# Gated branch merge and second-stage modulation phase: accumulator assignment, modulation matmuls by column strips, and their semaphores

A Trainium2 kernel in raw Bass, reviewed for correctness before it was run.

## The reference

~~~python
import jax, jax.numpy as jnp
from jax import lax
import numpy as np
D_MODEL = 1024
BATCH = 1
SEQ = 1024
DEPTH = 1
DEC_BATCH = 8
DEC_SEQ = 8
PAST_LEN = 1024
PAGE_SIZE = 128
HG_HEADS = 4
HG_DK = 128
HG_DV = 128
HG_KW = HG_HEADS * HG_DK
HG_WIDTH = HG_HEADS * HG_DV
HG_CHUNK = 32
FOX_HEADS = 8
FOX_DH = 64
FOX_WIDTH = FOX_HEADS * FOX_DH
Q_BLOCK = 128
D_FF = 4 * D_MODEL
N_BRANCH = 2
N_MOD = 6
RMS_EPS = 1e-6
SPLIT_SIZES = (HG_KW, HG_KW, HG_WIDTH, HG_WIDTH, FOX_WIDTH, FOX_WIDTH, FOX_WIDTH, FOX_HEADS, N_BRANCH * D_MODEL)
IN_COLS = sum(SPLIT_SIZES)
SPLIT_IDX = [int(i) for i in np.cumsum(SPLIT_SIZES)[:-1]]
kernel_name = "hybrid_hgrn2_fox_adaln_step"
def rmsnorm(x, w):
    x32 = x.astype(jnp.float32)
    r = x32 * lax.rsqrt(jnp.mean(x32 * x32, axis=-1, keepdims=True) + RMS_EPS)
    return (r * w.astype(jnp.float32)).astype(x.dtype)
def hgrn_chunked(q, k, v, logf, s0):
    B, L, H, DK = q.shape
    DV = v.shape[-1]
    C = HG_CHUNK if L % HG_CHUNK == 0 else L
    n = L // C
    def to_chunks(a):
        return jnp.moveaxis(a.astype(jnp.float32).reshape(B, n, C, H, a.shape[-1]), 1, 0)
    causal = jnp.tril(jnp.ones((C, C), dtype=bool))
    def step(S, inp):
        qc, kc, vc, gc = inp
        b = jnp.cumsum(gc, axis=1)
        qt = qc * jnp.exp(b)
        kt = kc * jnp.exp(-b)
        a = jnp.where(causal, jnp.einsum('bthk,bshk->bhts', qt, kt), 0.0)
        o = jnp.einsum('bchk,bhkv->bchv', qt, S) + jnp.einsum('bhts,bshv->bthv', a, vc)
        bl = b[:, -1:]
        S = jnp.exp(bl[:, 0])[..., None] * S + jnp.einsum('bshk,bshv->bhkv', kc * jnp.exp(bl - b), vc)
        return S, o
    S, o = lax.scan(step, s0.astype(jnp.float32), (to_chunks(q), to_chunks(k), to_chunks(v), to_chunks(logf)))
    o = jnp.moveaxis(o, 0, 1).reshape(B, L, H, DV)
    return o.astype(v.dtype), S.astype(s0.dtype)
def fox_attend(q, k, v, dq, dk, q_pos, k_pos):
    B, Lq, H, Dh = q.shape
    bq = Q_BLOCK if Lq % Q_BLOCK == 0 else Lq
    nb = Lq // bq
    scale = Dh ** -0.5
    qs = jnp.moveaxis(q.reshape(B, nb, bq, H, Dh), 1, 0)
    dqs = jnp.moveaxis(dq.reshape(B, nb, bq, H), 1, 0)
    qps = q_pos.reshape(nb, bq)
    dk_t = jnp.transpose(dk, (0, 2, 1))[:, :, None, :]
    def blk(args):
        qb, dqb, qpb = args
        s = jnp.einsum('bqhd,bkhd->bhqk', qb, k, preferred_element_type=jnp.float32) * scale
        s = s + jnp.transpose(dqb, (0, 2, 1))[..., None] - dk_t
        mask = k_pos[None, :] <= qpb[:, None]
        s = jnp.where(mask, s, -jnp.inf)
        p = jax.nn.softmax(s, axis=-1)
        return jnp.einsum('bhqk,bkhd->bqhd', p.astype(v.dtype), v)
    o = lax.map(blk, (qs, dqs, qps))
    return jnp.moveaxis(o, 0, 1).reshape(B, Lq, H, Dh)
def token_mixer(h, lw, lb, s0, past):
    B, L, _ = h.shape
    hq, hf, hi, hg, fq, fk, fv, ff, mg = jnp.split(h @ lw['w_in'], SPLIT_IDX, axis=-1)
    hf32 = hf.astype(jnp.float32)
    f = lb + (1.0 - lb) * jax.nn.sigmoid(hf32)
    g_log = jnp.log(f)
    k_in = (1.0 - lb) * jax.nn.sigmoid(-hf32)
    q_h = hq.reshape(B, L, HG_HEADS, HG_DK) * (HG_DK ** -0.5)
    o_h, s_new = hgrn_chunked(q_h, k_in.reshape(B, L, HG_HEADS, HG_DK),
                              hi.reshape(B, L, HG_HEADS, HG_DV),
                              g_log.reshape(B, L, HG_HEADS, HG_DK), s0)
    o_h = rmsnorm(o_h, lw['hg_onorm']) * jax.nn.silu(hg.reshape(B, L, HG_HEADS, HG_DV))
    br_h = o_h.reshape(B, L, HG_WIDTH) @ lw['w_br_h']
    q_f = fq.reshape(B, L, FOX_HEADS, FOX_DH)
    k_f = fk.reshape(B, L, FOX_HEADS, FOX_DH)
    v_f = fv.reshape(B, L, FOX_HEADS, FOX_DH)
    logf = jax.nn.log_sigmoid(ff.astype(jnp.float32) + lw['fox_b_f'].astype(jnp.float32))
    if past is None:
        kk, vv, lf_all = k_f, v_f, logf
    else:
        pk, pv, plf = past
        kk = jnp.concatenate([pk, k_f], axis=1)
        vv = jnp.concatenate([pv, v_f], axis=1)
        lf_all = jnp.concatenate([plf.astype(jnp.float32), logf], axis=1)
    Lk = kk.shape[1]
    D = jnp.cumsum(lf_all, axis=1)
    k_pos = jnp.arange(Lk, dtype=jnp.int32)
    q_pos = k_pos[Lk - L:]
    o_f = fox_attend(q_f, kk, vv, D[:, Lk - L:], D, q_pos, k_pos)
    br_f = o_f.reshape(B, L, FOX_WIDTH) @ lw['w_br_f']
    g_h, g_f = jnp.split(jax.nn.sigmoid(mg), N_BRANCH, axis=-1)
    y = (g_h * br_h + g_f * br_f) @ lw['w_out']
    return y, (k_f, v_f, logf.astype(h.dtype), s_new)
def layer(x, c, lw, lb, s0, past):
    mod = (jax.nn.silu(c) @ lw['ada_w'] + lw['ada_b'])[:, None, :]
    sh1, sc1, gt1, sh2, sc2, gt2 = jnp.split(mod, N_MOD, axis=-1)
    h = rmsnorm(x, lw['n1_pre']) * (1.0 + sc1) + sh1
    y, new_state = token_mixer(h, lw, lb, s0, past)
    x = x + gt1 * rmsnorm(y, lw['n1_post'])
    h = rmsnorm(x, lw['n2_pre']) * (1.0 + sc2) + sh2
    u = jnp.square(jax.nn.relu(h @ lw['w_up'])) @ lw['w_down']
    x = x + gt2 * rmsnorm(u, lw['n2_post'])
    return x, new_state
def setup_inputs(seed: int = 0) -> dict:
    key = jax.random.key(seed)
    ks = jax.random.split(key, 32)
    f32 = jnp.float32
    def nrm(k, shape, scale):
        return jax.random.normal(k, shape, f32) * scale
    n_pages = PAST_LEN // PAGE_SIZE
    n_used = DEC_BATCH * n_pages
    n_phys = n_used + max(1, n_used // 4)
    page_table = jax.random.permutation(ks[0], n_phys)[:n_used].reshape(DEC_BATCH, n_pages).astype(jnp.int32)
    return {
        'x_prompt': nrm(ks[1], (BATCH, SEQ, D_MODEL), 1.0),
        'x_sample': nrm(ks[2], (DEC_BATCH, DEC_SEQ, D_MODEL), 1.0),
        'c_prompt': nrm(ks[3], (BATCH, D_MODEL), 1.0),
        'c_sample': nrm(ks[4], (DEC_BATCH, D_MODEL), 1.0),
        'cache_k': nrm(ks[5], (DEPTH, n_phys, PAGE_SIZE, FOX_HEADS, FOX_DH), 1.0),
        'cache_v': nrm(ks[6], (DEPTH, n_phys, PAGE_SIZE, FOX_HEADS, FOX_DH), 1.0),
        'cache_logf': jax.nn.log_sigmoid(2.0 + nrm(ks[7], (DEPTH, n_phys, PAGE_SIZE, FOX_HEADS), 1.0)),
        'state_hgrn': nrm(ks[8], (DEPTH, DEC_BATCH, HG_HEADS, HG_DK, HG_DV), 0.5),
        'page_table': page_table,
        'ada_w': nrm(ks[9], (DEPTH, D_MODEL, N_MOD * D_MODEL), 0.5 * D_MODEL ** -0.5),
        'ada_b': nrm(ks[10], (DEPTH, N_MOD * D_MODEL), 0.02),
        'norm_mix_pre': 1.0 + nrm(ks[11], (DEPTH, D_MODEL), 0.02),
        'norm_mix_post': 1.0 + nrm(ks[12], (DEPTH, D_MODEL), 0.02),
        'norm_mlp_pre': 1.0 + nrm(ks[13], (DEPTH, D_MODEL), 0.02),
        'norm_mlp_post': 1.0 + nrm(ks[14], (DEPTH, D_MODEL), 0.02),
        'w_in': nrm(ks[15], (DEPTH, D_MODEL, IN_COLS), D_MODEL ** -0.5),
        'hgrn_lower_bounds': nrm(ks[16], (DEPTH + 1, HG_KW), 0.1),
        'hgrn_onorm': 1.0 + nrm(ks[17], (DEPTH, HG_DV), 0.02),
        'fox_b_f': 2.0 + nrm(ks[18], (DEPTH, FOX_HEADS), 0.1),
        'w_br_h': nrm(ks[19], (DEPTH, HG_WIDTH, D_MODEL), HG_WIDTH ** -0.5),
        'w_br_f': nrm(ks[20], (DEPTH, FOX_WIDTH, D_MODEL), FOX_WIDTH ** -0.5),
        'w_out': nrm(ks[21], (DEPTH, D_MODEL, D_MODEL), D_MODEL ** -0.5),
        'w_mlp_up': nrm(ks[22], (DEPTH, D_MODEL, D_FF), D_MODEL ** -0.5),
        'w_mlp_down': nrm(ks[23], (DEPTH, D_FF, D_MODEL), D_FF ** -0.5),
    }
def reference(x_prompt, x_sample, c_prompt, c_sample, cache_k, cache_v, cache_logf, state_hgrn, page_table,
              ada_w, ada_b, norm_mix_pre, norm_mix_post, norm_mlp_pre, norm_mlp_post, w_in,
              hgrn_lower_bounds, hgrn_onorm, fox_b_f, w_br_h, w_br_f, w_out, w_mlp_up, w_mlp_down):
    lb_all = jnp.cumsum(jax.nn.softmax(hgrn_lower_bounds.astype(jnp.float32), axis=0), axis=0)
    n_dec, n_pages = page_table.shape
    yp, ys = x_prompt, x_sample
    kp_l, vp_l, lfp_l, sp_l, ks_l, vs_l, lfs_l, ss_l = [], [], [], [], [], [], [], []
    for l in range(DEPTH):
        lw = {'ada_w': ada_w[l], 'ada_b': ada_b[l], 'n1_pre': norm_mix_pre[l], 'n1_post': norm_mix_post[l],
              'n2_pre': norm_mlp_pre[l], 'n2_post': norm_mlp_post[l], 'w_in': w_in[l],
              'hg_onorm': hgrn_onorm[l], 'fox_b_f': fox_b_f[l], 'w_br_h': w_br_h[l], 'w_br_f': w_br_f[l],
              'w_out': w_out[l], 'w_up': w_mlp_up[l], 'w_down': w_mlp_down[l]}
        lb = lb_all[l]
        s0 = jnp.zeros((x_prompt.shape[0], HG_HEADS, HG_DK, HG_DV), x_prompt.dtype)
        yp, (kp, vp, lfp, sp) = layer(yp, c_prompt, lw, lb, s0, None)
        past_k = cache_k[l][page_table].reshape(n_dec, n_pages * PAGE_SIZE, FOX_HEADS, FOX_DH)
        past_v = cache_v[l][page_table].reshape(n_dec, n_pages * PAGE_SIZE, FOX_HEADS, FOX_DH)
        past_lf = cache_logf[l][page_table].reshape(n_dec, n_pages * PAGE_SIZE, FOX_HEADS)
        ys, (kss, vss, lfs, ss) = layer(ys, c_sample, lw, lb, state_hgrn[l], (past_k, past_v, past_lf))
        kp_l.append(kp); vp_l.append(vp); lfp_l.append(lfp); sp_l.append(sp)
        ks_l.append(kss); vs_l.append(vss); lfs_l.append(lfs); ss_l.append(ss)
    k_prompt = jnp.stack(kp_l)
    v_prompt = jnp.stack(vp_l)
    logf_prompt = jnp.stack(lfp_l)
    s_prompt = jnp.stack(sp_l)
    k_sample = jnp.stack(ks_l)
    v_sample = jnp.stack(vs_l)
    logf_sample = jnp.stack(lfs_l)
    s_sample = jnp.stack(ss_l)
    return (yp, ys, k_prompt, v_prompt, logf_prompt, s_prompt, k_sample, v_sample, logf_sample, s_sample)
_drawn_inputs = setup_inputs
def setup_inputs(seed=0):
    import zlib
    import numpy as np
    out = dict(_drawn_inputs(seed))
    spreads = {}
    factors = {'norm_mix_pre': 2.936,
     'norm_mix_post': 62.491,
     'norm_mlp_pre': 80.337,
     'norm_mlp_post': 113.319,
     'hgrn_onorm': 23.368,
     'cache_v': 2.953,
     'cache_logf': 64.0,
     'cache_k': 3.017}
    for name, (base, spread) in spreads.items():
        noise = np.random.default_rng([zlib.crc32(name.encode()), seed]).standard_normal(out[name].shape)
        drawn = base * np.exp(spread * noise) if base else spread * noise
        out[name] = __import__('jax').numpy.asarray(drawn.astype(out[name].dtype))
    for name, factor in factors.items():
        out[name] = (out[name] * factor).astype(out[name].dtype)
    return out
~~~

## The kernel before

This version passed the check below.

Parts that the change does not touch are left out, as marked.

~~~python
from contextlib import ExitStack
import concourse.bass as bass
from concourse import mybir
F32 = mybir.dt.float32
F32R = mybir.dt.float32r
BF16 = mybir.dt.bfloat16
I32 = mybir.dt.int32
ALU = mybir.AluOpType
ACT = mybir.ActivationFunctionType
AX = mybir.AxisListType.X
P = 128
NEG = -1e30
EPS = 1e-6
HG_CHUNK = 32
def build_layer(nc, x_prompt, x_sample, c_prompt, c_sample, cache_k, cache_v, cache_logf, state_hgrn, page_table,
                ada_w, ada_b, norm_mix_pre, norm_mix_post, norm_mlp_pre, norm_mlp_post, w_in, hgrn_lower_bounds,
                hgrn_onorm, fox_b_f, w_br_h, w_br_f, w_out, w_mlp_up, w_mlp_down,
                y_prompt, y_sample, k_prompt, v_prompt, logf_prompt, s_prompt, k_sample, v_sample, logf_sample,
                s_sample):
    _, L, D = x_prompt.shape
    NB, LS, _ = x_sample.shape
    TS = NB * LS
    T = L + TS
    KD = D // P
    NT = L // P
    _, NPHYS, PAGE, FH, DH = cache_k.shape
    NPG = page_table.shape[1]
    PAST = NPG * PAGE
    HH, DK, DV = state_hgrn.shape[2:]
    HW, FW = HH * DK, FH * DH
    FF = w_mlp_up.shape[2]
    NM = ada_w.shape[2] // P
    NC = 1 + NB
    G = FW // P
    CP = P // HG_CHUNK
    NCH = L // HG_CHUNK
    NM1 = 2 * KD
    MB = 512
    NMB = FF // MB
    UT = MB // P
    assert (L, D, TS, PAGE, DK, DV, DH, KD, G, HH) == (1024, 1024, 64, P, P, P, 64, 8, 4, 4)
    O_HQ, O_HF, O_HI, O_HG = 0, HW, 2 * HW, 3 * HW
    O_FQ, O_FK, O_FV = 4 * HW, 4 * HW + FW, 4 * HW + 2 * FW
    O_FF = O_FV + FW
    O_MG = O_FF + FH
# ... lines 46 to 48 left out
    NV = V_L1 + HH
    U_FF, U_FOX, U_HG = 0, 1, 1 + 3 * G
    U_MG = U_HG + 4 * HH
    U_OUT = U_MG + 2 * KD
    U_MLP = U_OUT + KD
# ... lines 54 to 69 left out
    x1_dram = nc.dram_tensor("x1_scratch", [P, KD, T], F32, kind="Internal").ap()
    with ExitStack() as ctx:
        def sb(name, shape, dt=F32):
            return ctx.enter_context(nc.sbuf_tensor(name, shape, dt))
        def sem(name):
            return ctx.enter_context(nc.semaphore(name))
# ... lines 76 to 109 left out
        with nc.sbuf_tensor("mix", [P, G + HH, T], F32) as mix:
            pass
        u_hi, u_lo = sb("u_hi", [P, UT, T], F32R), sb("u_lo", [P, UT, T], F32R)
        WORK = 16320
        with nc.sbuf_tensor("work_r", [P, WORK], F32R) as work_r:
            pass
        work = sb("work", [P, WORK])
        def cut_r(at, n, rows=P):
            assert at + n <= WORK
            return work_r[0:rows, at:at + n]
        def cut(at, *shape, rows=P):
            n = 1
            for s in shape:
# ... lines 123 to 130 left out
        psum = ctx.enter_context(nc.psum_tensor("psum", [P, 8 * 512], F32))
        def bank(i, a=0, b=512, rows=P):
            return psum[0:rows, 512 * i + a:512 * i + b]
        SIDE = (T - 512) // 2
        PIECES = [(0, SIDE), (SIDE, SIDE + 512), (SIDE + 512, T)]
        def acc(slot):
            return psum[:, 1536 * slot + 512 - SIDE:1536 * slot + 512 - SIDE + T]
        raw_landed = [sem("raw_landed0"), sem("raw_landed1")]
# ... lines 139 to 153 left out
                  "lf_new_moved", "d_ready"))
        tok_tr, tok_copied, new_stashed, kv_stored = map(sem, ("tok_tr", "tok_copied", "new_stashed", "kv_stored"))
        scores_ready, max_ready, probs_ready, rinv_ready, probs_tr, pt_copied, pv_done, o_copied = map(
            sem, ("scores_ready", "max_ready", "probs_ready", "rinv_ready", "probs_tr", "pt_copied", "pv_done",
                  "o_copied"))
        bias_zeroed, pick_set, r_spread, r_copied = map(sem, ("bias_zeroed", "pick_set", "r_spread", "r_copied"))
        sk_landed, sv_landed = [sem("sk_landed0"), sem("sk_landed1")], [sem("sv_landed0"), sem("sv_landed1")]
        sq_ready, sk_tr, sk_copied_dve, sk_copied_act, ss_ready, smax_ready, sexp_ready = map(
            sem, ("sq_ready", "sk_tr", "sk_copied_dve", "sk_copied_act", "ss_ready",
                  "smax_ready", "sexp_ready"))
        sp_tr, spt_ready, spt_high, spv_half, spv_done, so_copied, so_tr = map(
            sem, ("sp_tr", "spt_ready", "spt_high", "spv_half", "spv_done", "so_copied", "so_tr"))
        sig_ready, f_ready, g_ready, b_ready, eb_ready, hg_ops, hv_tr, hv_copied, hkd_tr, hkd_copied = map(
            sem, ("sig_ready", "f_ready", "g_ready", "b_ready", "eb_ready", "hg_ops", "hv_tr", "hv_copied", "hkd_tr",
                  "hkd_copied"))
        a_ready, a_masked, ds_ready, s_ready, ho_ready, ho_copied, hss_ready, hms_ready, hrstd, hn_ready = map(
            sem, ("a_ready", "a_masked", "ds_ready", "s_ready", "ho_ready", "ho_copied", "hss_ready", "hms_ready",
                  "hrstd", "hn_ready"))
        ho_tr, ho_mixed, s0_landed, state_stored, sds_ready, s_new_ready, masked_ready = map(
            sem, ("ho_tr", "ho_mixed", "s0_landed", "state_stored", "sds_ready", "s_new_ready", "masked_ready"))
        br_landed = [sem("br_landed0"), sem("br_landed1")]
        br_ready, br_read, br_added, ada_rest_landed, ada_rest_ready, ada_rest_read = map(
            sem, ("br_ready", "br_read", "br_added", "ada_rest_landed", "ada_rest_ready", "ada_rest_read"))
        y_sq, ss_tr, ms_ready, rstd_ready, rb_ready, rb_copied, x1_ready, x1_stored, xT_ready = map(
            sem, ("y_sq", "ss_tr", "ms_ready", "rstd_ready", "rb_ready", "rb_copied", "x1_ready", "x1_stored",
                  "xT_ready"))
        h2_scaled, h2_raw, h2_split, sq_zeroed, hg_zeroed, down_half, ones_set, v_spread = map(
            sem, ("h2_scaled", "h2_raw", "h2_split", "sq_zeroed", "hg_zeroed", "down_half", "ones_set", "v_spread"))
        relu_ready, u_hi_ready, u_lo_ready, down_copied, down_free = map(
            sem, ("relu_ready", "u_hi_ready", "u_lo_ready", "down_copied", "down_free"))
        fin_ready, fin_tr, fin_copied, stored = map(sem, ("fin_ready", "fin_tr", "fin_copied", "stored"))
        x1_back = sem("x1_back")
        fin_stored = [sem("fin_stored0"), sem("fin_stored1")]
        x1_sq, fin_sq, merged_split, x_again_landed = map(
            sem, ("x1_sq", "fin_sq", "merged_split", "x_again_landed"))
        order = ("pe", "act", "dve", "pool")
        passed = {e: sem(f"waits_passed_{e}") for e in order + ("sp",)}
# ... lines 191 to 199 left out
        def split_hi(act, n, slot, landed):
            act.wait_ge(raw_landed[slot], landed)
            if not (isinstance(n, int) and n < 2):
                act.wait_ge(unit_done, n - 1)
            nc.scalar.activation(w_hi[:, slot, :], w_raw[:, slot, :], ACT.Copy).then_inc(w_hi_ready, 1)
        def split_lo(dve, n, slot):
            dve.wait_ge(w_hi_ready, n + 1)
            nc.vector.tensor_sub(w_lo[:, slot, :], w_raw[:, slot, :], w_hi[:, slot, :].bitcast(F32))\
                .then_inc(w_lo_ready, 1)
        def number(base, per, it, j):
            return base + j + per * it, (base + j) % 2, 16 * ((base + j) // 2 + 1) + 16 * (per // 2) * it
        def channel_tile(slot, acc_slot, k):
            out = acc(acc_slot)
            wh, wl = (w[:, slot, P * k:P * k + P] for w in (w_hi, w_lo))
# ... lines 214 to 217 left out
            return last
        def project(pe, n, slot, acc_no=None, acc_slot=None, acc_free=False, parts_ready=None):
            acc_no, acc_slot = (n, slot) if acc_no is None else (acc_no, acc_slot)
            pe.wait_ge(w_lo_ready, n + 1)
            pe.wait_ge(w_hi_ready, n + 1)
            if not (acc_free or (isinstance(n, int) and n < 2)):
                pe.wait_ge(acc_read, acc_no - 1)
            for k in range(KD):
                if parts_ready:
                    sem_of, before = parts_ready
                    pe.wait_ge(sem_of, before + k + 1)
                last = channel_tile(slot, acc_slot, k)
            last.then_inc(unit_done, 1)
        ada_ring = [cut(4096 * i, 4096) for i in range(3)]
        xs_tile = cut(12288, 1024, rows=TS)
# ... lines 233 to 265 left out
        ring = hg_at + 3456
        states = [cut(ring + P * i, P) for i in range(8)]
        a_mask = [cut(ring + 1024, P), cut(ring + 1152, P)]
        a_mask_s = cut(ring + 1280, TS, rows=TS)
        s_states = cut(ring + 1344, NB, DV)
        kd_by_b = cut(ring + 2368, NB, DK, rows=TS)
        q_by_b_room = cut(ring + 3392, NB * (TS + LS))
        q_by_b = q_by_b_room[:, 0:NB * TS].rearrange("p (b t) -> p b t", t=TS)
        q_by_b_own = q_by_b_room.rearrange("p (b t) -> p b t", t=TS + LS)[:, :, 0:LS]
        h_ms = cut(ring + 3392 + 576, NT + 1)
        merged = cut(0, KD, T)
        br_raw = [cut(KD * T, 1024), cut(KD * T + 1024, 1024)]
        ada_raw = cut(KD * T + 2048 + 3 * T, 1024)
        gate_h, gate_f, br_tmp = (cut(KD * T + 2048 + T * i, T) for i in range(3))
        yT = cut(0, KD, T)
        rb = cut(KD * T, T)
        sq = [cut(KD * T + T, T), cut(KD * T + 2 * T, T)]
        t1 = [cut(KD * T + 3 * T, T), cut(KD * T + 4 * T, T)]
        xs_again = cut(KD * T + 5 * T, 1024, rows=TS)
        relu = [cut(KD * T, T), cut(KD * T + T, T)]
        usq = cut(KD * T + 2 * T, T)
        down = [cut(KD * T + 3 * T, T), cut(KD * T + 4 * T, T)]
        x1_all = h_hi[:, :, :].bitcast(F32)
        out_tok = [cut(KD * T + 5 * T, NT + 1, P), cut(KD * T + T, NT + 1, P)]
        BR_BANK = (6, 7, 6, 6, 7, 6)
        ssq = {1: t1[1], 2: t1[1], 3: cut(KD * T + 5 * T, T)}
        def score_span(a):
            n = P * (a // 2 + 1)
            return 1024 * (a % 2) + (0 if n <= 512 else 512 - n // 2), n
        def by_batch(ap):
            return ap.rearrange("p (b l) -> p b l", l=LS)
        def per_batch(v, d):
            return v[:, d, 1:NC].unsqueeze(2).broadcast_to([P, NB, LS])
        block = ctx.enter_context(nc.Block())
        @block.sync
        def _(sp):
            def rows(at, n, src):
                sp.dma_start(vec_rows[at:at + n, :], src).then_inc(vecs_landed, 16)
            rows(V_AB, NM, ada_b[0].rearrange("(k p) -> k p", p=P))
            rows(V_N1, KD, norm_mix_pre[0].rearrange("(k p) -> k p", p=P))
# ... lines 306 to 314 left out
            for i in range(3):
                sp.dma_start(ada_ring[i].rearrange("p (k n) -> p k n", n=512), ada_v[:, :, 512 * i:512 * i + 512])\
                    .then_inc(ada_landed[i], 16)
            sp.wait_ge(ada_used, 1)
            sp.dma_start(ada_ring[0].rearrange("p (k n) -> p k n", n=512), ada_v[:, :, 3 * 512:4 * 512])\
                .then_inc(ada_landed[0], 16)
            def load(n, slot, src, width=P):
                if not (isinstance(n, int) and n < 2):
                    sp.wait_ge(w_lo_ready, n - 1)
                    if not isinstance(n, int):
                        past_waits(sp, "sp")
# ... lines 326 to 328 left out
            for g in range(G):
                for j, off in enumerate((O_FK, O_FQ, O_FV)):
                    n, slot, _ = number(U_FOX, 0, 0, 3 * g + j)
                    load(n, slot, w_in_v[:, :, off + P * g:off + P * g + P])
            def load_heads(first, last):
                for i in range(first, last):
                    h, off = i // 4, (O_HF, O_HQ, O_HI, O_HG)[i % 4]
                    load(U_HG + i, (U_HG + i) % 2, w_in_v[:, :, off + P * h:off + P * h + P])
            def load_pages(page, dst, src, landed, part):
                for t in range(NPG // 2 * part, NPG // 2 * part + NPG // 2):
                    sp.dma_start(dst[:, t, :], src[bass.ds(page[t], 1), :, :].rearrange("a p n -> p (a n)"))\
# ... lines 340 to 398 left out
        def _(pool):
# ... lines 400 to 512 left out
            with pool.Fori(0, HH) as h:
                pool.dma_start(s_states, state_hgrn[0, :, bass.ds(h, 1), :, :].rearrange("b a k v -> k b (a v)"))\
                    .then_inc(s0_landed, 16)
                pool.wait_ge(hv_copied, h + 1)
                for t in range(NT):
                    if t >= 2:
# ... lines 519 to 530 left out
                past_waits(pool, "pool")
                pool.dma_start(s_sample[0, :, bass.ds(h, 1), :, :].rearrange("b a k v -> k b (a v)"), s_states)\
                    .then_inc(state_stored, 16)
                pool.wait_ge(state_stored, 32 * h + 32)
                pool.sem_inc(states_free, 1)
            phase_end(pool, "pool", 5)
            def load_br(d, slot):
                v = br_raw[slot].rearrange("p (k n) -> p k n", n=P)
                pool.dma_start(v[:, 0:HH, :], w_bh_v[:, :, bass.ds(d * P, P)]).then_inc(br_landed[slot], 16)
                pool.dma_start(v[:, HH:HH + G, :], w_bf_v[:, :, bass.ds(d * P, P)]).then_inc(br_landed[slot], 16)
            load_br(0, 0)
            load_br(1, 1)
            for m in range(NM - NM1):
                if m:
                    pool.wait_ge(ada_used, NM1 // 4 + m)
                pool.dma_start(ada_raw.rearrange("p (k n) -> p k n", n=P),
                               ada_v[:, :, P * (NM1 + m):P * (NM1 + m) + P]).then_inc(ada_rest_landed, 16)
                if m % 4 == 3 and m // 4 < KD - 2:
                    pool.wait_ge(br_ready, 6 * (m // 4) + 6)
                    load_br(m // 4 + 2, m // 4 % 2)
            phase_end(pool, "pool", 6)
            pool.memset(ssq[1], 0.0)
            pool.drain()
            pool.sem_inc(sq_free, 2)
            for t in range(NT):
                pool.dma_start(xall[:, t, :], xp_v[:, t, :]).then_inc(x_again_landed, 16)
            pool.dma_start(xs_again, xs_v).then_inc(x_again_landed, 16)
            def rstd(k):
                pool.wait_ge(ms_ready, k)
                nc.gpsimd.tensor_tensor(stat[:, :], stat[:, :], half[:, :], ALU.pow).then_inc(rstd_ready, 1)
            def add_squares(k, squares, ready, count):
                pool.wait_ge(ready, count)
# ... lines 563 to 582 left out
            with pool.Fori(0, NMB - 1) as it:
                for j in range(KD):
                    add_down(it, j)
            pool.wait_ge(unit_done, U_MLP + 2 * UT * (NMB - 1) + UT)
            pool.dma_start(x1_all, x1_dram).then_inc(x1_back, 16)
            pool.drain()
# ... lines 589 to 591 left out
        def _(act):
# ... lines 593 to 599 left out
            act.wait_ge(vecs_tr, 1)
            ACTIVATE(vec[:, :], bank(6, 0, NV), ACT.Copy).then_inc(vecs_copied, 1)
            ACTIVATE(c_act[:, :], bank(7, 0, NC * KD), ACT.Silu).then_inc(c_ready, 1)
            act.wait_ge(x_landed, 16 * NT)
            act.wait_ge(xs_landed, 16)
# ... lines 605 to 690 left out
            def sample(b, last=False):
# ... lines 692 to 696 left out
                act.wait_ge(sp_tr, b + 1)
                ACTIVATE(sPT[:, 4:8, :].rearrange("p a b -> p (a b)"), bank(6), ACT.Copy).then_inc(spt_high, 1)
            odd_keys(0)
            with act.Fori(0, NB - 1) as b:
# ... lines 701 to 703 left out
            with act.Fori(0, HH) as h:
                hi(U_HG, 4, h, 1)
                act.wait_ge(unit_done, 4 * h + (U_HG + 1))
                a0 = acc(U_HG % 2)
                ACTIVATE(hK, a0, ACT.Sigmoid, scale=-1.0)
                ACTIVATE(hF, a0, ACT.Sigmoid)
                act.drain().then_inc(acc_read, 1)
                hi(U_HG, 4, h, 2)
                act.wait_ge(unit_done, 4 * h + (U_HG + 2))
                ACTIVATE(hQ, acc((U_HG + 1) % 2), ACT.Copy, scale=float(DK) ** -0.5).then_inc(acc_read, 1)
                act.wait_ge(f_ready, h + 1)
                ACTIVATE(hF, hF, ACT.Ln).then_inc(g_ready, 1)
                hi(U_HG, 4, h, 3)
                act.wait_ge(unit_done, 4 * h + (U_HG + 3))
                ACTIVATE(hV, acc(U_HG % 2), ACT.Copy).then_inc(acc_read, 1)
                act.wait_ge(b_ready, h + 1)
                ACTIVATE(hE, hB, ACT.Exp)
                ACTIVATE(hN, hB, ACT.Exp, scale=-1.0)
                act.drain().then_inc(eb_ready, 1)
                hi(U_HG, 4, h, 4)
                act.wait_ge(unit_done, 4 * h + (U_HG + 4))
                ACTIVATE(hS, acc((U_HG + 1) % 2), ACT.Silu).then_inc(acc_read, 1)
                for t in range(NT + 1):
                    r = P if t < NT else TS
                    act.wait_ge(ho_ready, (NT + 1) * h + t + 1)
                    ACTIVATE(h_otok[0:r, t, :], bank(4 + t % 2 if t < NT else 6, 0, P, rows=r), ACT.Copy).then_inc(ho_copied, 1)
                    act.drain()
                    ACTIVATE(hF[0:r, P * (t % 2):P * (t % 2) + P], h_otok[0:r, t, :],
                             ACT.Square, accum_out=h_ms[0:r, t:t + 1])
                act.drain().then_inc(hss_ready, 1)
            phase_end(act, "act", 5)
            with act.Fori(0, KD // 2) as it:
                for dd in range(2):
                    for j, dst in enumerate((gate_h, gate_f)):
                        hi(U_MG, 4, it, 2 * dd + j + 1)
                        n, slot, _ = number(U_MG, 4, it, 2 * dd + j)
                        act.wait_ge(unit_done, n + 1)
                        ACTIVATE(dst, acc(slot), ACT.Sigmoid).then_inc(acc_read, 1)
                    act.wait_ge(br_added, 2 * it + dd + 1)
            for d in range(KD):
                ACTIVATE(h_hi[:, d, :], merged[:, d, :], ACT.Copy).then_inc(h_raw, 1)
            phase_end(act, "act", 6)
            with act.Fori(0, KD // 2) as it:
                for j in range(2):
                    hi(U_OUT, 2, it, j + 1)
                    n, slot, _ = number(U_OUT, 2, it, j)
                    act.wait_ge(unit_done, n + 1)
                    act.wait_ge(sq_free, 2 * it + j + 1)
                    ACTIVATE(sq[j], acc(slot), ACT.Square)
                    ACTIVATE(yT[:, bass.ds(2 * it + j, 1), :].rearrange("p a b -> p (a b)"), acc(slot), ACT.Copy)
                    act.drain().then_inc(acc_read, 1)
            def norm_rows(k):
                act.wait_ge(rb_ready, k)
                ACTIVATE(rb, psum[:, 0:T], ACT.Copy).then_inc(rb_copied, 1)
            norm_rows(1)
            for d in range(KD):
                act.wait_ge(x1_ready, d + 1)
                act.dma_start(x1_dram[:, d, :], yT[:, d, :]).then_inc(x1_stored, 16)
                act.wait_ge(sq_free, KD + (d if d else 1))
                ACTIVATE(sq[d % 2], yT[:, d, :], ACT.Square).then_inc(x1_sq, 1)
            norm_rows(2)
            for d in range(KD):
                act.wait_ge(h2_scaled, d + 1)
                ACTIVATE(h_hi[:, d, 0:L], t1[d % 2][:, 0:L], ACT.Identity, bias=mod[:, 3 * KD + d, 0:1])
                act.drain().then_inc(h2_raw, 1)
            act.wait_ge(x1_stored, 16 * KD)
            phase_end(act, "act", 7)
            def squares(d):
# ... lines 772 to 775 left out
            def mlp_block(it, last=False):
                for j in range(UT):
                    hi(U_MLP, 2 * UT, it, j + 1)
                    n, slot, _ = number(U_MLP, 2 * UT, it, j)
                    act.wait_ge(unit_done, n + 1)
                    ACTIVATE(relu[j % 2], acc((U_MLP + j) % 2), ACT.Relu).then_inc(acc_read, 1)
                    act.drain().then_inc(relu_ready, 1)
                    ACTIVATE(u_hi[:, j, :], relu[j % 2], ACT.Square).then_inc(u_hi_ready, 1)
                for j in range(UT):
# ... lines 785 to 787 left out
                    for i in range(2):
                        act.wait_ge(*((down_half, UT * it + j + 1), (unit_done, n + 1))[i])
                        act.wait_ge(down_free, KD * it + (2 * j + i + 1))
                        ACTIVATE(down[i], acc((U_MLP + i) % 2), ACT.Copy).then_inc(acc_read, 1)
                        act.drain().then_inc(down_copied, 1)
                    if last and j >= 1:
# ... lines 794 to 812 left out
        def _(dve):
# ... lines 814 to 999 left out
            def head(h, last=False):
# ... lines 1001 to 1029 left out
                v.tensor_copy(h_kdtok[0:TS, NT, :], bank(2, 0, P, rows=TS))
                dve.drain().then_inc(hkd_copied, 1)
                v.tensor_tensor(kd_by_b, h_kdtok[0:TS, NT, :].unsqueeze(1).broadcast_to([TS, NB, DK]),
                                batch_mask[:, :].unsqueeze(2).broadcast_to([TS, NB, DK]), ALU.mult)
# ... lines 1034 to 1062 left out
                dve.wait_ge(hss_ready, h + 1)
                v.tensor_scalar(h_ms, h_ms, 1.0 / DV, EPS, ALU.mult, ALU.add).then_inc(hms_ready, 1)
                dve.wait_ge(hrstd, h + 1)
                v.tensor_tensor(h_otok[:, 0:NT, :], h_otok[:, 0:NT, :],
# ... lines 1067 to 1069 left out
                if not last:
                    lo(U_HG, 4, h, 5)
                mixed_head = mix[:, bass.ds(h + G, 1), :].rearrange("p a b -> p (a b)")
                for i, (a, b, src) in enumerate(((L, T, bank(2, 0, TS)), (0, L, psum[:, 3072:3072 + L]))):
                    dve.wait_ge(ho_tr, 2 * h + i + 1)
                    v.scalar_tensor_tensor(mixed_head[:, a:b], src, vec[:, V_ON:V_ON + 1], hS[:, a:b], ALU.mult,
                                           ALU.mult).then_inc(ho_mixed, 1)
            lo(U_HG, 4, 0, 1)
            with dve.Fori(0, HH - 1) as h:
                head(h)
            head(HH - 1, last=True)
            phase_end(dve, "dve", 5)
            with dve.Fori(0, KD // 2) as it:
                for dd in range(2):
                    d = 2 * it + dd
                    def ada_tile(m):
                        dve.wait_ge(ada_used, 8 * it + (NM1 // 4 + 4 * dd + m + 1))
                        at = 8 * it + (NM1 + 4 * dd + m)
                        v.tensor_tensor(mod[:, bass.ds(at, 1), :].rearrange("p a c -> p (a c)"),
                                        bank((6, 7, 7, 7)[m], 0, NC), vec[:, bass.ds(at, 1)].broadcast_to([P, NC]),
                                        ALU.add).then_inc(ada_rest_read, 1)
                    def branch(first):
                        for i in range(first, first + 3):
                            a, b = PIECES[i % 3]
                            dve.wait_ge(br_ready, 6 * d + i + 1)
                            v.tensor_mul(dst[:, a:b] if i < 3 else br_tmp[:, a:b], bank(BR_BANK[i], 0, b - a),
                                         (gate_h if i < 3 else gate_f)[:, a:b]).then_inc(br_read, 1)
                    lo(U_MG, 4, it, 2 * dd + 1)
                    ada_tile(0)
                    lo(U_MG, 4, it, 2 * dd + 2)
                    ada_tile(1)
                    dve.wait_ge(acc_read, 4 * it + (U_MG + 2 * dd + 2))
                    dst = merged[:, bass.ds(d, 1), :].rearrange("p a b -> p (a b)")
                    branch(0)
                    ada_tile(2)
                    branch(3)
                    ada_tile(3)
                    dve.drain()
                    v.tensor_add(dst, dst, br_tmp)
                    dve.drain().then_inc(br_added, 1)
            for d in range(KD):
                dve.wait_ge(h_raw, 2 * KD + d + 1)
                v.tensor_sub(h_lo[:, d, :], merged[:, d, :], h_hi[:, d, :].bitcast(F32)).then_inc(merged_split, 1)
            phase_end(dve, "dve", 6)
            times_norm(post1, 2, V_P1, False)
            times_norm(pre2, 4, V_N2, True)
            times_norm(post2, 5, V_P2, False)
            dve.drain()
            def mean_square(k):
                dve.wait_ge(ss_tr, k)
                for a, b, r in ((0, NT, P), (NT, NT + 1, TS)):
                    s = stat[0:r, a:b]
                    v.tensor_scalar(s, bank(6, a, b, rows=r), 1.0 / D, EPS, ALU.mult, ALU.add)
                    dve.drain()
                    v.scalar_tensor_tensor(s, bank(6, 16 + a, 16 + b, rows=r), 1.0 / D, s, ALU.mult, ALU.add)
                dve.drain().then_inc(ms_ready, 1)
            def scaled(dst, y, m, d):
                v.scalar_tensor_tensor(dst[:, 0:L], y[:, 0:L], m[:, d, 0:1], rb[:, 0:L], ALU.mult, ALU.mult)
                dve.drain()
            y_s = yT[:, :, L:T]
            h2_s = sq[0][:, 0:KD * TS].rearrange("p (d t) -> p d t", t=TS)
            def samples_with(dst, src, m, op):
                v.tensor_tensor(dst.rearrange("p d (b l) -> p d b l", l=LS), src.rearrange("p d (b l) -> p d b l", l=LS),
                                m[:, :, 1:NC].unsqueeze(3).broadcast_to([P, KD, NB, LS]), op)
                dve.drain()
            def samples_by_rms(dst):
                v.tensor_tensor(dst, dst, rb[:, L:T].unsqueeze(1).broadcast_to([P, KD, TS]), ALU.mult)
                dve.drain()
# ... lines 1138 to 1141 left out
            samples_with(y_s, y_s, post1, ALU.mult)
            dve.wait_ge(rb_copied, 1)
            samples_by_rms(y_s)
            dve.wait_ge(xT_ready, 1)
            v.tensor_tensor(y_s, y_s, bank(7).rearrange("p (d t) -> p d t", t=TS), ALU.add)
            for d in range(KD):
                scaled(t1[0], yT[:, d, :], post1, d)
                dve.wait_ge(xT_ready, d + 2)
                v.tensor_add(yT[:, d, 0:L], t1[0][:, 0:L], psum[:, 1536 * (d % 2):1536 * (d % 2) + L])
                dve.drain().then_inc(x1_ready, 1)
            mean_square(2)
            samples_with(h2_s, y_s, pre2, ALU.mult)
            dve.wait_ge(rb_copied, 2)
            samples_by_rms(h2_s)
            samples_with(h2_s, h2_s, mod[:, 3 * KD:4 * KD, :], ALU.add)
# ... lines 1157 to 1214 left out
        def _(pe):
# ... lines 1216 to 1417 left out
            def head(h, last_one=False):
# ... lines 1419 to 1432 left out
                for t in range(NT + 1):
                    if t < NT:
                        cols = slice(P * t, P * t + P)
                        if t >= 2:
                            pe.wait_ge(a_masked, (NT + 1) * h + t - 1)
                        mm(bank(2 + t % 2, 0, P), hN[:, cols], hQ[:, cols], start=True, stop=True).then_inc(a_ready, 1)
                        if t >= 2:
                            pe.wait_ge(s_ready, NCH * h + CP * (t - 1))
# ... lines 1441 to 1444 left out
                    if e >= 0:
# ... lines 1446 to 1457 left out
                        last.then_inc(ho_ready, 1)
                mm(bank(2, 0, TS, rows=TS), hN[:, L:T], hQ[:, L:T], start=True, stop=True).then_inc(a_ready, 1)
                pe.wait_ge(masked_ready, h + 1)
                pe.wait_ge(s_ready, NCH * h + NCH)
# ... lines 1462 to 1476 left out
                pe.wait_ge(hn_ready, h + 1)
                past_waits(pe, "pe")
                tr(bank(2, 0, TS), h_otok[0:TS, NT, :], ident[0:TS, 0:TS]).then_inc(ho_tr, 1)
                for t in range(NT):
                    last = tr(psum[:, 3072 + P * t:3072 + P * t + P], h_otok[:, t, :], ident[:, :])
                last.then_inc(ho_tr, 1)
                pe.wait_ge(ho_mixed, 2 * h + 1)
            project(pe, U_HG, U_HG % 2)
            with pe.Fori(0, HH - 1) as h:
                head(h)
            head(HH - 1, last_one=True)
            phase_end(pe, "pe", 5)
            with pe.Fori(0, KD // 2) as it:
                for dd in range(2):
                    d = 2 * it + dd
                    def ada_tile(m, gate_after):
                        pe.wait_ge(ada_rest_landed, 64 * d + (16 * m + 16))
                        pe.wait_ge(*gate_after)
                        w = ada_raw.rearrange("p (k n) -> p k n", n=P)
                        for k in range(KD):
                            last = mm(bank((6, 7, 7, 7)[m], 0, NC), w[:, k, :], c_cols[:, k, :], start=(k == 0),
                                      stop=(k == KD - 1))
                        last.then_inc(ada_used, 1)
                    def branch(first):
                        for i in range(first, first + 3):
                            a, b = PIECES[i % 3]
                            if i in (0, 1):
                                pe.wait_ge(ada_rest_read, 4 * d + i + 1)
                            elif i == 4:
                                pe.wait_ge(ada_rest_read, 4 * d + 3)
                            else:
                                pe.wait_ge(br_read, 6 * d + {2: 1, 3: 3, 5: 4}[i])
                            for k in range(4):
                                kw = k if i < 3 else HH + k
                                km = G + k if i < 3 else k
                                last = mm(bank(BR_BANK[i], 0, b - a), w_br[:, kw, :], mix[:, km, a:b], start=(k == 0),
                                          stop=(k == 3))
                            last.then_inc(br_ready, 1)
                    w_br = br_raw[dd].rearrange("p (k n) -> p k n", n=P)
                    n, slot, _ = number(U_MG, 4, it, 2 * dd)
                    project(pe, n, slot)
                    ada_tile(0, (consts_ready, 1))
                    n, slot, _ = number(U_MG, 4, it, 2 * dd + 1)
                    project(pe, n, slot)
                    ada_tile(1, (consts_ready, 1))
                    pe.wait_ge(br_landed[dd], 32 * it + 32)
                    branch(0)
                    ada_tile(2, (br_read, 6 * d + 2))
                    branch(3)
                    ada_tile(3, (br_read, 6 * d + 5))
                    pe.wait_ge(ada_rest_read, 4 * d + 4)
                    pe.wait_ge(br_read, 6 * d + 6)
            phase_end(pe, "pe", 6, wait=False)
            def norm_rows(k, last_squares):
                for i, (squares, ready, count) in enumerate((
                        (ssq[k], sq_free, 1 + KD * k - (k - 1)),
                        ((relu if k == 3 else sq)[(KD - 1) % 2],) + last_squares)):
                    pe.wait_ge(ready, count)
                    for t in range(NT + 1):
                        r = P if t < NT else TS
                        last = mm(bank(6, 16 * i + t, 16 * i + t + 1, rows=r), squares[:, P * t:P * t + r],
                                  ones[:, 0:1], start=True, stop=True)
                last.then_inc(ss_tr, 1)
                pe.wait_ge(rstd_ready, k)
                for t in range(NT + 1):
                    r = P if t < NT else TS
                    last = mm(psum[:, P * t:P * t + r], stat[0:r, t:t + 1].broadcast_to([r, P]), ident[0:r, 0:r],
                              start=True, stop=True)
                last.then_inc(rb_ready, 1)
            n, slot, _ = number(U_OUT, 0, 0, 0)
            project(pe, n, slot, parts_ready=(merged_split, 0))
# ... lines 1548 to 1556 left out
            for d in range(KD):
                last = tr(bank(7, TS * d, TS * d + TS), xs_again[:, P * d:P * d + P], ident[0:TS, 0:TS])
            last.then_inc(xT_ready, 1)
            norm_rows(1, (acc_read, U_OUT + KD))
            pe.wait_ge(rb_copied, 1)
            for d in range(KD):
                if d >= 2:
                    pe.wait_ge(x1_ready, d - 1)
                base = 1536 * (d % 2)
                for t in range(NT):
                    last = tr(psum[:, base + P * t:base + P * t + P], xall[:, t, P * d:P * d + P], ident[:, :])
                last.then_inc(xT_ready, 1)
            pe.wait_ge(x1_ready, KD)
            norm_rows(2, (x1_sq, KD))
            pe.wait_ge(rb_copied, 2)
            phase_end(pe, "pe", 7, wait=False)
            def mlp_block(it, last=False):
# ... lines 1574 to 1577 left out
                for j in range(UT):
                    n, slot, _ = number(U_MLP, 2 * UT, it, UT + j)
                    pe.wait_ge(w_hi_ready, n + 1)
                    pe.wait_ge(w_lo_ready, n + 1)
                    for i in range(2):
# ... lines 1583 to 1610 left out
_INS = ['x_prompt', 'x_sample', 'c_prompt', 'c_sample', 'cache_k', 'cache_v', 'cache_logf', 'state_hgrn', 'page_table',
        'ada_w', 'ada_b', 'norm_mix_pre', 'norm_mix_post', 'norm_mlp_pre', 'norm_mlp_post', 'w_in',
        'hgrn_lower_bounds', 'hgrn_onorm', 'fox_b_f', 'w_br_h', 'w_br_f', 'w_out', 'w_mlp_up', 'w_mlp_down']
def kernel(**inputs):
# ... lines 1615 to 1624 left out
    for name in _INS:
        a = _np.ascontiguousarray(inputs[name])
        arrays[f"in_{name}"] = a
        args.append(nc.dram_tensor(f"in_{name}", a.shape, _mybir.dt.from_np(a.dtype), kind="ExternalInput").ap())
    for i, shape in enumerate(outs):
        args.append(nc.dram_tensor(f"out_{i}", tuple(shape), F32, kind="ExternalOutput").ap())
# ... lines 1631 to 1634 left out
~~~

## The change

The phase that gates and merges the two branches is rearranged so that both gate projections use accumulator 0 and both branch products use the whole of accumulator 1. Each branch is then gated by one wide VectorE multiply instead of three pieces in banks 6 and 7. The remaining 32 modulation tiles are computed with a zero-padded 32-column `c_wide` as the stationary operand and the streamed `ada_w` rows as the moving operand. Four column strips fill bank 6, and the result is copied, transposed into bank 7 and added to the bias four tiles at a time. `ada_w` is double-buffered, with one landing semaphore per buffer, and its matmuls are interleaved into the gate projections.

~~~diff
--- before.py
+++ after.py
@@ -162,21 +162,22 @@
             sem, ("sq_ready", "sk_tr", "sk_copied_dve", "sk_copied_act", "ss_ready",
                   "smax_ready", "sexp_ready"))
         sp_tr, spt_ready, spt_high, spv_half, spv_done, so_copied, so_tr = map(
             sem, ("sp_tr", "spt_ready", "spt_high", "spv_half", "spv_done", "so_copied", "so_tr"))
-        sig_ready, f_ready, g_ready, b_ready, eb_ready, hg_ops, hv_tr, hv_copied, hkd_tr, hkd_copied = map(
-            sem, ("sig_ready", "f_ready", "g_ready", "b_ready", "eb_ready", "hg_ops", "hv_tr", "hv_copied", "hkd_tr",
+        f_ready, g_ready, b_ready, eb_ready, hg_ops, hv_tr, hv_copied, hkd_tr, hkd_copied = map(
+            sem, ("f_ready", "g_ready", "b_ready", "eb_ready", "hg_ops", "hv_tr", "hv_copied", "hkd_tr",
                   "hkd_copied"))
         a_ready, a_masked, ds_ready, s_ready, ho_ready, ho_copied, hss_ready, hms_ready, hrstd, hn_ready = map(
             sem, ("a_ready", "a_masked", "ds_ready", "s_ready", "ho_ready", "ho_copied", "hss_ready", "hms_ready",
                   "hrstd", "hn_ready"))
         ho_tr, ho_mixed, s0_landed, state_stored, sds_ready, s_new_ready, masked_ready = map(
             sem, ("ho_tr", "ho_mixed", "s0_landed", "state_stored", "sds_ready", "s_new_ready", "masked_ready"))
         br_landed = [sem("br_landed0"), sem("br_landed1")]
-        br_ready, br_read, br_added, ada_rest_landed, ada_rest_ready, ada_rest_read = map(
-            sem, ("br_ready", "br_read", "br_added", "ada_rest_landed", "ada_rest_ready", "ada_rest_read"))
-        y_sq, ss_tr, ms_ready, rstd_ready, rb_ready, rb_copied, x1_ready, x1_stored, xT_ready = map(
-            sem, ("y_sq", "ss_tr", "ms_ready", "rstd_ready", "rb_ready", "rb_copied", "x1_ready", "x1_stored",
+        br_ready, br_read, br_added, mod_copied, mod_tr, mod_added, c_spread = map(
+            sem, ("br_ready", "br_read", "br_added", "mod_copied", "mod_tr", "mod_added", "c_spread"))
+        ada_rest_landed = [sem("ada_rest_landed0"), sem("ada_rest_landed1")]
+        ss_tr, ms_ready, rstd_ready, rb_ready, rb_copied, x1_ready, x1_stored, xT_ready = map(
+            sem, ("ss_tr", "ms_ready", "rstd_ready", "rb_ready", "rb_copied", "x1_ready", "x1_stored",
                   "xT_ready"))
         h2_scaled, h2_raw, h2_split, sq_zeroed, hg_zeroed, down_half, ones_set, v_spread = map(
             sem, ("h2_scaled", "h2_raw", "h2_split", "sq_zeroed", "hg_zeroed", "down_half", "ones_set", "v_spread"))
         relu_ready, u_hi_ready, u_lo_ready, down_copied, down_free = map(
@@ -274,10 +275,12 @@
         q_by_b_own = q_by_b_room.rearrange("p (b t) -> p b t", t=TS + LS)[:, :, 0:LS]
         h_ms = cut(ring + 3392 + 576, NT + 1)
         merged = cut(0, KD, T)
         br_raw = [cut(KD * T, 1024), cut(KD * T + 1024, 1024)]
-        ada_raw = cut(KD * T + 2048 + 3 * T, 1024)
-        gate_h, gate_f, br_tmp = (cut(KD * T + 2048 + T * i, T) for i in range(3))
+        gate_h, gate_f = (cut(KD * T + 2048 + T * i, T) for i in range(2))
+        mod_cols = cut(KD * T + 2048 + 2 * T, P)
+        ada_rest = [cut(KD * T + 2048 + 3 * T + 1024 * i, 2, 512) for i in range(2)]
+        c_wide = cut(KD * T + 4096 + 3 * T, KD, 32)
         yT = cut(0, KD, T)
         rb = cut(KD * T, T)
         sq = [cut(KD * T + T, T), cut(KD * T + 2 * T, T)]
         t1 = [cut(KD * T + 3 * T, T), cut(KD * T + 4 * T, T)]
@@ -286,9 +289,8 @@
         usq = cut(KD * T + 2 * T, T)
         down = [cut(KD * T + 3 * T, T), cut(KD * T + 4 * T, T)]
         x1_all = h_hi[:, :, :].bitcast(F32)
         out_tok = [cut(KD * T + 5 * T, NT + 1, P), cut(KD * T + T, NT + 1, P)]
-        BR_BANK = (6, 7, 6, 6, 7, 6)
         ssq = {1: t1[1], 2: t1[1], 3: cut(KD * T + 5 * T, T)}
         def score_span(a):
             n = P * (a // 2 + 1)
             return 1024 * (a % 2) + (0 if n <= 512 else 512 - n // 2), n
@@ -539,16 +541,20 @@
                 pool.dma_start(v[:, 0:HH, :], w_bh_v[:, :, bass.ds(d * P, P)]).then_inc(br_landed[slot], 16)
                 pool.dma_start(v[:, HH:HH + G, :], w_bf_v[:, :, bass.ds(d * P, P)]).then_inc(br_landed[slot], 16)
             load_br(0, 0)
             load_br(1, 1)
-            for m in range(NM - NM1):
-                if m:
-                    pool.wait_ge(ada_used, NM1 // 4 + m)
-                pool.dma_start(ada_raw.rearrange("p (k n) -> p k n", n=P),
-                               ada_v[:, :, P * (NM1 + m):P * (NM1 + m) + P]).then_inc(ada_rest_landed, 16)
-                if m % 4 == 3 and m // 4 < KD - 2:
-                    pool.wait_ge(br_ready, 6 * (m // 4) + 6)
-                    load_br(m // 4 + 2, m // 4 % 2)
+            pool.memset(c_wide, 0.0)
+            pool.drain()
+            pool.tensor_copy(c_wide[:, :, 0:NC], c_act[:, :].rearrange("p (c k) -> p k c", k=KD)).then_inc(c_spread, 1)
+            for i in range(4 * KD):
+                if i >= 2:
+                    pool.wait_ge(ada_used, NM1 // 4 + i - 1)
+                k, at = 2 * (i % 4), P * NM1 + 512 * (i // 4)
+                pool.dma_start(ada_rest[i % 2], ada_v[:, k:k + 2, at:at + 512]).then_inc(ada_rest_landed[i % 2], 16)
+                d = (i - 5) // 4
+                if i % 4 == 1 and 0 <= d < KD - 2:
+                    pool.wait_ge(br_ready, 2 * d + 2)
+                    load_br(d + 2, d % 2)
             phase_end(pool, "pool", 6)
             pool.memset(ssq[1], 0.0)
             pool.drain()
             pool.sem_inc(sq_free, 2)
@@ -731,15 +737,19 @@
                     ACTIVATE(hF[0:r, P * (t % 2):P * (t % 2) + P], h_otok[0:r, t, :],
                              ACT.Square, accum_out=h_ms[0:r, t:t + 1])
                 act.drain().then_inc(hss_ready, 1)
             phase_end(act, "act", 5)
+            act.sem_inc(mod_copied, 1)
             with act.Fori(0, KD // 2) as it:
                 for dd in range(2):
                     for j, dst in enumerate((gate_h, gate_f)):
                         hi(U_MG, 4, it, 2 * dd + j + 1)
                         n, slot, _ = number(U_MG, 4, it, 2 * dd + j)
                         act.wait_ge(unit_done, n + 1)
-                        ACTIVATE(dst, acc(slot), ACT.Sigmoid).then_inc(acc_read, 1)
+                        ACTIVATE(dst, acc(0), ACT.Sigmoid).then_inc(acc_read, 1)
+                    act.wait_ge(ada_used, 8 * it + (NM1 // 4 + 4 * dd + 4))
+                    act.wait_ge(mod_tr, 2 * it + dd + 1)
+                    ACTIVATE(mod_cols, bank(6, 0, P), ACT.Copy).then_inc(mod_copied, 1)
                     act.wait_ge(br_added, 2 * it + dd + 1)
             for d in range(KD):
                 ACTIVATE(h_hi[:, d, :], merged[:, d, :], ACT.Copy).then_inc(h_raw, 1)
             phase_end(act, "act", 6)
@@ -1078,36 +1088,28 @@
             with dve.Fori(0, HH - 1) as h:
                 head(h)
             head(HH - 1, last=True)
             phase_end(dve, "dve", 5)
+            dve.sem_inc(mod_added, 1)
+            dve.sem_inc(br_read, 1)
             with dve.Fori(0, KD // 2) as it:
                 for dd in range(2):
                     d = 2 * it + dd
-                    def ada_tile(m):
-                        dve.wait_ge(ada_used, 8 * it + (NM1 // 4 + 4 * dd + m + 1))
-                        at = 8 * it + (NM1 + 4 * dd + m)
-                        v.tensor_tensor(mod[:, bass.ds(at, 1), :].rearrange("p a c -> p (a c)"),
-                                        bank((6, 7, 7, 7)[m], 0, NC), vec[:, bass.ds(at, 1)].broadcast_to([P, NC]),
-                                        ALU.add).then_inc(ada_rest_read, 1)
-                    def branch(first):
-                        for i in range(first, first + 3):
-                            a, b = PIECES[i % 3]
-                            dve.wait_ge(br_ready, 6 * d + i + 1)
-                            v.tensor_mul(dst[:, a:b] if i < 3 else br_tmp[:, a:b], bank(BR_BANK[i], 0, b - a),
-                                         (gate_h if i < 3 else gate_f)[:, a:b]).then_inc(br_read, 1)
                     lo(U_MG, 4, it, 2 * dd + 1)
-                    ada_tile(0)
                     lo(U_MG, 4, it, 2 * dd + 2)
-                    ada_tile(1)
-                    dve.wait_ge(acc_read, 4 * it + (U_MG + 2 * dd + 2))
                     dst = merged[:, bass.ds(d, 1), :].rearrange("p a b -> p (a b)")
-                    branch(0)
-                    ada_tile(2)
-                    branch(3)
-                    ada_tile(3)
+                    for j, (out, gate) in enumerate(((dst, gate_h), (gate_f, gate_f))):
+                        dve.wait_ge(acc_read, 4 * it + (U_MG + 2 * dd + j + 1))
+                        dve.wait_ge(br_ready, 4 * it + (2 * dd + j + 1))
+                        v.tensor_mul(out, acc(1), gate).then_inc(br_read, 1)
                     dve.drain()
-                    v.tensor_add(dst, dst, br_tmp)
+                    v.tensor_add(dst, dst, gate_f)
                     dve.drain().then_inc(br_added, 1)
+                    at = 8 * it + (NM1 + 4 * dd)
+                    dve.wait_ge(mod_tr, 2 * it + dd + 2)
+                    v.tensor_tensor(mod[:, bass.ds(at, 4), :], bank(7, 0, P).rearrange("p (m x) -> p m x", x=32)[:, :, 0:NC],
+                                    vec[:, bass.ds(at, 4)].unsqueeze(2).broadcast_to([P, 4, NC]), ALU.add)\
+                        .then_inc(mod_added, 1)
             for d in range(KD):
                 dve.wait_ge(h_raw, 2 * KD + d + 1)
                 v.tensor_sub(h_lo[:, d, :], merged[:, d, :], h_hi[:, d, :].bitcast(F32)).then_inc(merged_split, 1)
             phase_end(dve, "dve", 6)
@@ -1485,48 +1487,50 @@
             with pe.Fori(0, HH - 1) as h:
                 head(h)
             head(HH - 1, last_one=True)
             phase_end(pe, "pe", 5)
+            pe.wait_ge(c_spread, 1)
+            pe.sem_inc(mod_tr, 1)
             with pe.Fori(0, KD // 2) as it:
                 for dd in range(2):
                     d = 2 * it + dd
-                    def ada_tile(m, gate_after):
-                        pe.wait_ge(ada_rest_landed, 64 * d + (16 * m + 16))
-                        pe.wait_ge(*gate_after)
-                        w = ada_raw.rearrange("p (k n) -> p k n", n=P)
+                    def mod_pair(i):
+                        pe.wait_ge(ada_rest_landed[i % 2], 32 * d + (16 * (i // 2) + 16))
+                        if i == 0:
+                            pe.wait_ge(mod_copied, d + 1)
+                        for k in (2 * i, 2 * i + 1):
+                            for c in range(4):
+                                last = mm(bank(6, 0, P)[32 * c:32 * c + 32, :], c_wide[:, k, :],
+                                          ada_rest[i % 2][:, k % 2, P * c:P * c + P], start=(k == 0), stop=(k == KD - 1))
+                        last.then_inc(ada_used, 1)
+                    def gate(j):
+                        n, slot, _ = number(U_MG, 4, it, 2 * dd + j)
+                        pe.wait_ge(w_lo_ready, n + 1)
+                        pe.wait_ge(w_hi_ready, n + 1)
+                        pe.wait_ge(acc_read, n)
                         for k in range(KD):
-                            last = mm(bank((6, 7, 7, 7)[m], 0, NC), w[:, k, :], c_cols[:, k, :], start=(k == 0),
-                                      stop=(k == KD - 1))
-                        last.then_inc(ada_used, 1)
-                    def branch(first):
-                        for i in range(first, first + 3):
-                            a, b = PIECES[i % 3]
-                            if i in (0, 1):
-                                pe.wait_ge(ada_rest_read, 4 * d + i + 1)
-                            elif i == 4:
-                                pe.wait_ge(ada_rest_read, 4 * d + 3)
-                            else:
-                                pe.wait_ge(br_read, 6 * d + {2: 1, 3: 3, 5: 4}[i])
-                            for k in range(4):
-                                kw = k if i < 3 else HH + k
-                                km = G + k if i < 3 else k
-                                last = mm(bank(BR_BANK[i], 0, b - a), w_br[:, kw, :], mix[:, km, a:b], start=(k == 0),
-                                          stop=(k == 3))
-                            last.then_inc(br_ready, 1)
-                    w_br = br_raw[dd].rearrange("p (k n) -> p k n", n=P)
-                    n, slot, _ = number(U_MG, 4, it, 2 * dd)
-                    project(pe, n, slot)
-                    ada_tile(0, (consts_ready, 1))
-                    n, slot, _ = number(U_MG, 4, it, 2 * dd + 1)
-                    project(pe, n, slot)
-                    ada_tile(1, (consts_ready, 1))
-                    pe.wait_ge(br_landed[dd], 32 * it + 32)
+                            last = channel_tile(slot, 0, k)
+                            if k == KD - 1:
+                                last.then_inc(unit_done, 1)
+                            if k % 4 == 3:
+                                mod_pair(2 * j + k // 4)
+                    def branch(j):
+                        w_br = br_raw[dd].rearrange("p (k n) -> p k n", n=P)
+                        if j == 0:
+                            pe.wait_ge(br_landed[dd], 32 * it + 32)
+                        pe.wait_ge(br_read, 4 * it + (2 * dd + j + 1))
+                        for k in range(4):
+                            for a, b in PIECES:
+                                last = mm(acc(1)[:, a:b], w_br[:, 4 * j + k, :], mix[:, (G, 0)[j] + k, a:b],
+                                          start=(k == 0), stop=(k == 3))
+                        last.then_inc(br_ready, 1)
+                    gate(0)
                     branch(0)
-                    ada_tile(2, (br_read, 6 * d + 2))
-                    branch(3)
-                    ada_tile(3, (br_read, 6 * d + 5))
-                    pe.wait_ge(ada_rest_read, 4 * d + 4)
-                    pe.wait_ge(br_read, 6 * d + 6)
+                    gate(1)
+                    branch(1)
+                    pe.wait_ge(mod_copied, d + 2)
+                    pe.wait_ge(mod_added, d + 1)
+                    tr(bank(7, 0, P), mod_cols, ident[:, :]).then_inc(mod_tr, 1)
             phase_end(pe, "pe", 6, wait=False)
             def norm_rows(k, last_squares):
                 for i, (squares, ready, count) in enumerate((
                         (ssq[k], sq_free, 1 + KD * k - (k - 1)),
~~~

## The check

The check is the build for the chip, then a run in the instruction-level simulator with its race detector on. The run must end, and the outputs must be finite and agree with the reference within bounds. The ways it can end:

A. it passes
B. a data race: two accesses to the same memory (SBUF, PSUM or DRAM) that nothing orders, a PSUM bank conflict among them
C. a semaphore race: a wait that different increments can meet, or an increment or clear that is not ordered with a wait and can change what the wait sees
D. deadlock or hang: instructions wait on each other for ever, whether the build finds the cycle, the simulator stops, or the run times out
E. NaN or inf turns up in an output or on the way
F. wrong values: finite, but they differ from the reference by more than the check allows
G. a read of memory that was never written or still holds another tile's data, or an access out of bounds
H. the build refuses the kernel: no space, an operand or instruction that the hardware rules do not allow, or a check of the builder such as low-precision accumulation
I. the chip stops the program with an error

## The review, before the run

Sizes: T=1088, KD=8, U_MG=29, U_OUT=45. `acc(0)` covers banks 0–2 and `acc(1)` banks 3–5. Each entry of `PIECES` stays inside one bank.

**Accumulator 0.** All 16 gates use it, and `pe.wait_ge(acc_read, n)` means every earlier unit has been read. For n=29 this covers unit 28, which was also in slot 0. ScalarE reads after `unit_done >= n+1`. The weight buffers still alternate by `slot`.

**Accumulator 1.** `br_read` is primed to 1. Branch j of trip d waits for 2d+j+1, so all 2d+j earlier reads are done. VectorE waits for `br_ready` 2d+j+1. The risky spot is the end of the phase, because PE no longer waits for the last `br_read` and unit 45 writes slot 1. That `project` carries `parts_ready=(merged_split, 0)`, and `merged_split` comes from VectorE after the last multiply and two drains. It is ordered.

**Bank 6.** Pair 0 waits `mod_copied >= d+1`, primed to 1. ScalarE copies after `ada_used >= 4+4d+4`, and PE waits for d+2 before the transpose. No PE write overlaps the read.

**Bank 7 and `mod_cols`.** ScalarE overwrites `mod_cols` only after `mod_tr >= d+1`, which means transpose d-1 is done. PE overwrites bank 7 after `mod_added >= d+1`. VectorE reads after `mod_tr >= d+2`; the last value is 9, which is 1+8. The next bank 7 user transposes `xs_again`. Pool loads that only after `phase_end(pool, "pool", 6)`, so VectorE has finished.

**Streaming `ada_w`.** Each slot lands twice per trip, and the waits of 32d+16 and 32d+32 match. Pool refills tile i after `ada_used >= 4+i-1`, so tile i-2 has been consumed. Each semaphore has one DMA in flight. Tile i covers rows k=2(i%4) and columns 2048+512(i//4), which ends at 6144.

**Branch weights.** Pool reloads slot d%2 after `br_ready >= 2d+2`, at i=4d+5. Tile 4d+3, the last that gate(1) of trip d needs, is already issued, so there is no cycle.

**Deadlock.** VectorE's second `lo` needs ScalarE's `hi`, which needs gate 0 done and its raw weights landed. ScalarE's `ada_used` wait needs gate(1), which needs only gate 0's read. PE's `mod_copied` wait needs neither the current `br_added` nor the current `mod_added`. Every wait points backward.

**gate_f in place.** The multiply writes `gate_f`, drains, adds, then drains into `br_added`. ScalarE waits for `br_added` before rewriting either gate.

**Space.** `mod_cols` ends at 13056. `ada_rest` takes 14016–16064 and `c_wide` 16064–16320, exactly `WORK`. Pool drains between the memset and the copy, and PE waits on `c_spread`. All 128 rows of bank 6 are written because padding columns are zero, so the transpose reads no NaN.

**Layout.** Row 32c+b of bank 6 becomes column 32c+b after the transpose. The `(m x)` view with x=32, cut to NC=9, gives tile 4d+c and condition b. The largest slice is 44:48 of NM=48. Branch weights `4*j+k` and mix rows `(G, 0)[j] + k` equal the old indices. Arithmetic stays fp32.

**Names.** The unpackings have 9, 7 and 8 names and match their strings. Semaphore use rises by one net. Removed names do not appear in the visible code.

**Least trust.** The strips `bank(6, 0, P)[32 * c:32 * c + 32, :]` keep four accumulation groups open in one bank. The Trainium skill's page "PSUM — Partial Sum Buffer" says a first matmul clears bits per bank and written quadrant, so quadrant-aligned groups are independent. "TensorE: Matmul & The Clock Gate" allows column tiles at 0/32/64/96, taken from the output's start partition. What remains open is whether the hidden `mm` helper and the builder accept strip 96 in fp32 without an explicit position.

Chances: A 0.66, B 0.07, C 0.04, D 0.03, E 0.01, F 0.06, G 0.02, H 0.10, I 0.01.

Forecast: A.

## The result

The version passed the check. It also gave the right result on a Trainium2 chip.

## Why

No run with a part left out is shown. The pass shows that the whole held in what was run, and the reasons below come from the printed code.

**Accumulator 1 and the gates.** `acc(1)` covers words 1760 to 2848 of PSUM, which is banks 3 to 5. Each entry of `PIECES` fits in one bank. The phase has 16 branch products.
- VectorE primes `br_read` to 1, and PE waits `br_read >= 4 * it + (2 * dd + j + 1)`. A product therefore starts only after every earlier one has been multiplied out.
- VectorE waits for the same number on `br_ready`, which is not primed, so it waits for the current product.
- Without the extra 1, the first PE wait would face a VectorE that is itself waiting for the first product, and both would stop (not run).
- The last product is followed by unit 45, which uses slot 1. Its `project` waits on `acc_read` only to 44. What protects the last read is `parts_ready=(merged_split, 0)`, raised by VectorE after that multiply.

**Accumulator 0.** All 16 gates now use it, so two units may no longer be in flight. The wait became `pe.wait_ge(acc_read, n)`, where `project` has `acc_no - 1`. Keeping `n - 1` would let a gate overwrite banks 0 to 2 while ScalarE still reads the previous gate (not run).

**Bank 6.** Four strips, c = 0 to 3, are accumulated side by side over eight k, and each strip sets `start=(k == 0)`. By the Trainium skill's page "PSUM — Partial Sum Buffer", a first matmul clears the bits of its bank in the quadrants it writes.
- The strips start at rows 0, 32, 64 and 96, so none clears another's sum.
- `c_wide` has 32 columns, 9 of them data and the rest zero. All 128 rows that ScalarE copies are therefore written.
- With only 9 columns, rows 9 to 31 of each strip would hold what bank 6 kept from earlier (not run).

**The modulation chain.** For trip d, counted over 8 trips:
- `mod_pair(0)` waits `mod_copied >= d + 1`.
- ScalarE waits `ada_used >= 4d + 8` and `mod_tr >= d + 1`.
- The transpose waits `mod_copied >= d + 2` and `mod_added >= d + 1`.
- VectorE waits `mod_tr >= d + 2`.

With three counters primed to 1, each wait names exactly the earlier use it needs. Row 32c+b becomes column 32c+b after the transpose, and the view with `x=32` cut to `NC` picks condition b of tile 4d+c.

**Streams from Pool.** From i = 2 on, tile i waits for `ada_used >= 3 + i`, so tile i-2 has been consumed before its slot is refilled. Each slot has its own semaphore and lands twice per trip, which matches 32d+16 and 32d+32.

The reload of branch weights comes at i = 4d+5, after that tile's DMA. On PE, the pair that uses tile 4d+3 comes before `branch(1)`. If the `br_ready` wait stood before the DMA of tile 4d+3, Pool would wait for a branch that PE reaches only after that tile (not run).

**Not settled.** The bodies of `mm` and `phase_end` and most of `channel_tile` are left out. The barriers between phases, and the way these helpers choose a strip's position in the array, are not shown; the pass says only that they held in what was run.

## On a chip

This version also gave the right result on a Trainium2 chip, so the strips and the bank sharing held there in what was run. By the Trainium skill's page "PSUM — Partial Sum Buffer", a PSUM collision or a mistaken clear depends on physical banks and bits, and bits persist from earlier kernels. The check's race detector looks for PSUM bank conflicts, but a simulator pass alone is not a run on those physical banks and bits. Nothing shown says how many chip runs were made.

## The review in hindsight

The forecast was right. The step that decided it was checking the end of the phase, where PE no longer waits for the last `br_read`, and finding `parts_ready=(merged_split, 0)` on unit 45. The quadrant argument for the four strips was also sound, and the doubt about strip 96 was settled by the build and the run.

One step was loose: "ScalarE's `ada_used` wait needs gate(1), which needs only gate 0's read." In PE order, `gate(1)` stands behind `branch(0)`, which waits for `br_landed` and for `br_read` of the previous trip. It also needs its split weights and its `ada_rest` tiles. Those waits point backward too, so the conclusion stands, but the list of what had to be checked was too short.

## What to carry to other kernels

When a phase is regrouped so that fewer accumulators serve more work, recount each wait against the new reuse distance: here `acc_read` had to move from `n - 1` to `n`. Where a final wait is removed, find the next writer of that bank and the wait that covers it. Where several accumulation groups that each set `start` are open in one PSUM bank, check that no two of them write the same 32-partition quadrant, and check that every row a full-height copy reads has been written; here four strips padded to 32 columns fill all 128 rows.
